# A change to a kernel

A Trainium2 kernel in Tile. Each change is traced through the code before it is run; then its result is given, and at the end why.

## The inputs

From the reference program:

~~~python
D_MODEL = 1024
BATCH = 1
SEQ = 512
DEPTH = 2
N_MIXERS = 3
HEAD_DIM = 64
DIFF_HEADS = D_MODEL // (2 * HEAD_DIM)
ATTN_QBLOCK = 128
DIL_HEADS = D_MODEL // HEAD_DIM
DIL_PATTERNS = ((128, 1), (512, 4), (2048, 16))
DIL_QBLOCK = 64
RWKV_HEADS = D_MODEL // HEAD_DIM
DECAY_LORA = 64
AAA_LORA = 64
GATE_LORA = 128
MEM_LEN = 256
XATT_HEADS = 4
D_FF = 2816
CONV_WIDTH = 3
ALPHA = (2 * DEPTH) ** 0.25
BETA = (8 * DEPTH) ** -0.25
LN_EPS = 1e-5
GN_EPS = 64e-5
NEG_INF = -1e30
N_A = len(range(0, DEPTH, N_MIXERS))
N_B = len(range(1, DEPTH, N_MIXERS))
N_C = len(range(2, DEPTH, N_MIXERS))
kernel_name = "hybrid_diff_dilated_rwkv7_encoder"
_drawn_inputs = setup_inputs
def setup_inputs(seed: int = 0) -> dict:
    key = jax.random.key(seed)
    keys = iter(jax.random.split(key, 48))
    D, F, H, N = D_MODEL, D_FF, RWKV_HEADS, HEAD_DIM
    G = len(DIL_PATTERNS)
    inv = D ** -0.5
    def normal(shape, scale):
        return jax.random.normal(next(keys), shape, jnp.float32) * scale
    def uniform(shape, lo, hi):
        return jax.random.uniform(next(keys), shape, jnp.float32, lo, hi)
    return {
        "x": normal((BATCH, SEQ, D), 1.0),
        "mem": normal((BATCH, MEM_LEN, D), 1.0),
        "diff_w_qkv": normal((N_A, D, 3 * D), inv),
        "diff_lambda": normal((N_A, 4, HEAD_DIM), 0.1),
        "diff_subln": 1.0 + normal((N_A, 2 * HEAD_DIM), 0.02),
        "diff_w_o": normal((N_A, D, D), inv * BETA),
        "dil_w_qkv": normal((N_B, D, G * 3 * D), inv),
        "dil_w_o": normal((N_B, D, D), inv * BETA),
        "rwkv_mu": uniform((N_C, 2, 6, D), 0.0, 1.0),
        "rwkv_w_rkv": normal((N_C, 3, D, D), inv),
        "rwkv_w0": uniform((N_C, 2, D), -5.0, 0.0),
        "rwkv_w1": normal((N_C, 2, D, DECAY_LORA), inv),
        "rwkv_w2": normal((N_C, 2, DECAY_LORA, D), 0.1 * DECAY_LORA ** -0.5),
        "rwkv_a0": normal((N_C, 2, D), 0.1),
        "rwkv_a1": normal((N_C, 2, D, AAA_LORA), inv),
        "rwkv_a2": normal((N_C, 2, AAA_LORA, D), 0.1 * AAA_LORA ** -0.5),
        "rwkv_g1": normal((N_C, 2, D, GATE_LORA), inv),
        "rwkv_g2": normal((N_C, 2, GATE_LORA, D), GATE_LORA ** -0.5),
        "rwkv_k_k": 0.85 + normal((N_C, 2, D), 0.02),
        "rwkv_k_a": 1.0 + normal((N_C, 2, D), 0.02),
        "rwkv_r_k": normal((N_C, H, N), 0.1),
        "rwkv_gn_g": 1.0 + normal((N_C, D), 0.02),
        "rwkv_gn_b": normal((N_C, D), 0.02),
        "rwkv_w_o": normal((N_C, D, D), inv * BETA),
        "xatt_w_q": normal((DEPTH, D, D), inv),
        "xatt_w_kv": normal((DEPTH, D, 2 * D), inv),
        "xatt_w_o": normal((DEPTH, D, D), inv * BETA),
        "ffn_w_in": normal((DEPTH, D, 2 * F), inv),
        "ffn_conv_w": normal((DEPTH, CONV_WIDTH, F), CONV_WIDTH ** -0.5),
        "ffn_conv_b": normal((DEPTH, F), 0.02),
        "ffn_w_out": normal((DEPTH, F, D), F ** -0.5 * BETA),
        "ln_g": 1.0 + normal((DEPTH, 3, D), 0.02),
        "ln_b": normal((DEPTH, 3, D), 0.02),
    }
def setup_inputs(seed=0):
    import zlib
    import numpy as np
    out = dict(_drawn_inputs(seed))
    spreads = {}
    factors = {'diff_lambda': 8.0, 'diff_subln': 22.925, 'ffn_conv_b': 8.0}
    for name, (base, spread) in spreads.items():
        noise = np.random.default_rng([zlib.crc32(name.encode()), seed]).standard_normal(out[name].shape)
        drawn = base * np.exp(spread * noise) if base else spread * noise
        out[name] = jnp.asarray(drawn.astype(out[name].dtype))
    for name, factor in factors.items():
        out[name] = (out[name] * factor).astype(out[name].dtype)
    return out
~~~

## The kernel

This version passes the check below.

~~~python
from contextlib import ExitStack
import numpy as np
import concourse.bass as bass
import concourse.tile as tile
from concourse import mybir
from concourse._compat import with_exitstack
F32 = mybir.dt.float32
F32R = mybir.dt.float32r
AF = mybir.ActivationFunctionType
ALU = mybir.AluOpType
AX = mybir.AxisListType
D = 1024
SEQ = 512
MEM = 256
FF = 2816
NJ = FF // 128
DH = 8
LH = 16
XH = 4
ALPHA = 4.0 ** 0.25
EPS = 1e-5
NEG = -1e30
LOOK = 4
LEAD = 0.25
V1_AT = 2
def _perm(a):
    n = a.shape[-1]
    return a.reshape(32, 4, 4, n).transpose(2, 1, 0, 3).reshape(SEQ, n)
def _unperm(a):
    n = a.shape[-1]
    return a.reshape(4, 4, 32, n).transpose(2, 1, 0, 3).reshape(SEQ, n)
def _kt(a):
    k, n = a.shape
    return a.reshape(k // 128, 128, n).transpose(1, 0, 2).reshape(128, -1)
def _n_unit(w, u, half):
    return _kt(w[u * 256:(u + 1) * 256, half * 512:(half + 1) * 512])
def _nat_units(w):
    return [_n_unit(w, u, half) for half in range(2) for u in range(w.shape[0] // 256)]
def _out_units(w):
    return [_n_unit(w, u, half) for u in range(w.shape[0] // 256) for half in range(2)]
def _t_unit(w, c0):
    return _kt(w[:, c0:c0 + 128])
def _wall(i):
    u = []
    def cross(l):
        wq, wkv, wo = i["xatt_w_q"][l], i["xatt_w_kv"][l], i["xatt_w_o"][l]
        memT = i["mem"][0].T
        a = [_kt(memT[h * 512:(h + 1) * 512]) for h in range(2)]
        b = [_t_unit(wkv, m * 128) for m in range(8)]
        b += _nat_units(wkv[:, D:])
        b += [_t_unit(wq, m * 128) for m in range(8)]
        return a, b + _out_units(wo)
    def ffn(l):
        wi, wo = i["ffn_w_in"][l], i["ffn_w_out"][l]
        a = []
        for j in range(NJ):
            a += [_t_unit(wi, j * 128), _t_unit(wi, FF + j * 128)]
        return a + _out_units(wo)
    xT = _perm(i["x"][0]).T
    w = i["diff_w_qkv"][0]
    vu = _nat_units(w[:, 2 * D:])
    for n in range(4):
        u += [_kt(xT[n * 256:(n + 1) * 256]), vu[n]]
    for h in range(DH):
        u += [_t_unit(w, h * 128), _t_unit(w, D + h * 128)]
        if h == V1_AT:
            u += vu[4:]
    a, b = cross(0)
    o = _out_units(i["diff_w_o"][0])
    u += o + a + b + ffn(0)
    w = i["dil_w_qkv"][0]
    for p in range(LH // 2):
        for g in range(3):
            for s in range(2):
                u.append(_t_unit(w, (3 * g + s) * D + p * 128))
        v = np.concatenate([w[:, (3 * g + 2) * D + p * 128:(3 * g + 2) * D + (p + 1) * 128]
                            for g in range(3)], axis=1)
        u += [_kt(v[n * 256:(n + 1) * 256]) for n in range(4)]
    a, b = cross(1)
    o = _out_units(i["dil_w_o"][0])
    u += o + a + b + ffn(1)
    return np.concatenate([np.ascontiguousarray(a).ravel() for a in u])
def _tables():
    p = np.arange(SEQ)
    r, s, w = p // 128, (p // 32) % 4, p % 32
    t = 16 * w + 4 * s + r
    s1, w1 = s[:128], w[:128]
    dt = 16 * (w1[:, None] - w1[None]) + 4 * (s1[:, None] - s1[None])
    full = np.concatenate([-np.abs(dt - dr) for dr in range(-3, 4)], axis=1)
    dil = np.zeros((128, 4, 768), np.float32)
    uu = 4 * w1 + s1
    for q in range(4):
        d0 = np.abs(t[q * 128:(q + 1) * 128, None] - t[None])
        dil[:, q, :512] = np.where(d0 <= 64, -d0, NEG)
        d1 = np.abs(uu[:, None] - uu[None])
        dil[:, q, 512:640] = np.where(d1 <= 64, -4 * d1, NEG)
        d2 = np.abs(w1[:, None] - w1[None])
        dil[:, q, 640:] = np.where(s1[:, None] == s1[None], -16 * d2, NEG)
    return full.astype(np.float32), dil.astype(np.float32).reshape(128, -1), np.eye(128, dtype=np.float32)
@with_exitstack
def encoder(ctx: ExitStack, tc: tile.TileContext, wall, xin, lam, subln, conv, lngb, tabf, tabd, eye, out):
    nc = tc.nc
    PS = bass.MemoryType.PSUM
    const = ctx.enter_context(tc.tile_pool(name="const", bufs=1))
    acts = ctx.enter_context(tc.tile_pool(name="acts", bufs=2))
    wp = ctx.enter_context(tc.tile_pool(name="wp", bufs=6))
    st = ctx.enter_context(tc.tile_pool(name="st", bufs=4))
    dram = ctx.enter_context(tc.tile_pool(name="dram", bufs=1, space=bass.MemoryType.DRAM))
    pa = ctx.enter_context(tc.tile_pool(name="pa", bufs=2, space=PS))
    ident = const.tile([128, 128], F32, name="ident")
    mhalf = const.tile([128, 4], F32, name="mhalf")
    nc.vector.memset(mhalf, -0.5)
    state = {"off": 0, "n": 0}
    plan, queue = [], []
    def fetch(n):
        raw = wp.tile([128, 1024], F32, tag="raw", name=f"raw{state['n']}", bufs=3)
        o = state["off"]
        nc.sync.dma_start(raw[:, :n], wall[o:o + 128 * n].rearrange("(p n) -> p n", n=n))
        state["off"] = o + 128 * n
        state["n"] += 1
        return raw
    def split(n):
        raw = fetch(n)
        hi = wp.tile([128, 1024], F32R, tag="whi", name=f"whi{state['n']}")
        lo = wp.tile([128, 1024], F32R, tag="wlo", name=f"wlo{state['n']}")
        nc.scalar.copy(hi[:, :n], raw[:, :n])
        nc.vector.tensor_tensor(lo[:, :n], raw[:, :n], hi[:, :n].bitcast(F32), op=ALU.subtract)
        return hi, lo
    def expect(*items):
        plan.extend(items)
    def pump(k):
        while plan and len(queue) < k:
            if callable(plan[0]):
                if not plan[0]():
                    break
                plan.pop(0)
            else:
                queue.append(split(plan.pop(0)))
    def unit():
        pump(1 + LOOK)
        return queue.pop(0)
    def evac(ps, hi, lo, scale=None):
        if scale is None:
            nc.scalar.copy(hi, ps)
            nc.vector.tensor_tensor(lo, ps, hi.bitcast(F32), op=ALU.subtract)
        else:
            nc.scalar.mul(hi, ps, scale)
            nc.vector.scalar_tensor_tensor(lo, ps, scale, hi.bitcast(F32), op0=ALU.mult, op1=ALU.subtract)
    pe = {"now": 0.0}
    due = []
    def tick(dt):
        pe["now"] += dt
        while due and due[0][0] <= pe["now"]:
            due.pop(0)[1]()
    def flush():
        while due:
            due.pop(0)[1]()
    def mm3(ps, ah, al, bh, bl, start, stop):
        nc.tensor.matmul(ps, ah, bh, start=start, stop=False)
        nc.tensor.matmul(ps, ah, bl, start=False, stop=False)
        nc.tensor.matmul(ps, al, bh, start=False, stop=stop)
        n = 1
        for d in ps.shape[1:]:
            n *= d
        tick(max(3 * 216 * n // 512, 324))
    def bank(pool, tag):
        return pool.tile([128, 512], F32, tag=tag, name="ps_" + tag)
    def sl(k, n=128):
        return slice(k * n, k * n + n)
    def t_proj(ps, act, n=SEQ):
        xh, xl = act
        wh, wl = unit()
        for k in range(8):
            mm3(ps[:, :n], wh[:, sl(k)], wl[:, sl(k)], xh[:, k, :n], xl[:, k, :n], k == 0, k == 7)
            yield 3 * 216 * n // 512
    class Halves:
        def __init__(self, pss, act):
            self.pss, self.act = pss, act
            self.us = [unit() for _ in pss]
            self.half(0)
        def half(self, hf):
            xh, xl = self.act
            t = sl(hf, 256)
            for (wh, wl), ps in zip(self.us, self.pss):
                for k in range(8):
                    mm3(ps[:, t], wh[:, sl(k)], wl[:, sl(k)], xh[:, k, t], xl[:, k, t], k == 0, k == 7)
    def run(gen):
        for _ in gen:
            pass
    def take(gen, t):
        while t > 0:
            d = next(gen, None)
            if d is None:
                break
            t -= d
    def weave(main, fills, lead):
        cur, spent = 0, 0.0
        for pos in main:
            while cur < min(int(pos), len(fills)):
                run(fills[cur][0])
                cur, spent = cur + 1, 0.0
            while cur < len(fills):
                gen, total = fills[cur]
                goal = (pos + lead - cur) * total
                d = 0
                while spent < goal and d is not None:
                    d = next(gen, None)
                    spent += d or 0
                if d is not None:
                    break
                cur, spent = cur + 1, 0.0
        for gen, _ in fills[cur:]:
            run(gen)
    def new_act(name):
        h = acts.tile([128, 8, 512], F32R, tag="ah", name=name + "h")
        l = acts.tile([128, 8, 512], F32R, tag="al", name=name + "l")
        return h, l
    class OutNorm:
        def __init__(self, ln, nk, ktile):
            self.ln, self.nk, self.ktile = ln, nk, ktile
            self.acc, self.us, self.done = {}, {}, set()
        def part(self, u, q, hf):
            wh, wl = self.us[u][hf]
            for j in range(2):
                k = 2 * u + j
                ah, al = self.ktile(k)
                t, w = sl(q), sl(j, 512)
                mm3(self.acc[q][hf], ah[:, t], al[:, t], wh[:, w], wl[:, w], k == 0, k == self.nk - 1)
                yield 648
            self.done.add((u, q, hf))
        def load(self, u):
            if u not in self.us:
                self.us[u] = (unit(), unit())
        def early(self, q, banks):
            self.acc[q] = banks()
            for u in range(3):
                self.load(u)
                for hf in range(2):
                    yield from self.part(u, q, hf)
        def finish(self, banks, first, res, last, turns, lead_in):
            ln, nu = self.ln, self.nk // 2
            with ExitStack() as c:
                tp = c.enter_context(tc.tile_pool(name=f"tail{ln}", bufs=1, reuse_waits="tile"))
                gb = tp.tile([128, 2, D], F32, name="gb")
                nc.scalar.dma_start(gb, bass.AP(lngb.tensor, lngb.offset + ln * 2 * D, [[0, 128], [D, 2], [1, D]]))
                xs = [tp.tile([128, D], F32, name=f"xs{q}") for q in range(4)]
                for q in range(4):
                    nc.scalar.dma_start(xs[q], res[sl(q), :])
                ynext, act = None, None
                if not last:
                    ynext = dram.tile([SEQ, D], F32, name=f"y{ln}")
                    act = new_act(f"x{ln}")
                def left(u, q, hf):
                    if (u, q, hf) not in self.done:
                        run(self.part(u, q, hf))
                for group in first:
                    us, qs = group
                    for u in us:
                        self.load(u)
                    for q in qs:
                        if q not in self.acc:
                            self.acc[q] = banks(q)
                    for u in us:
                        for hf in range(2):
                            for q in qs:
                                left(u, q, hf)
                for u in range(nu):
                    self.load(u)
                ready = 0.0
                for q in range(4):
                    for hf in range(2):
                        for u in range(nu):
                            left(u, q, hf)
                    self.norm(q, xs[q], gb, out if last else ynext)
                    if not last:
                        ready = max(ready, pe["now"]) + 5200
                        for n in range(2):
                            due.append((ready + 700 * n,
                                        lambda q=q, n=n, x=xs[q]: self.turn(q, n, x, act, turns(q))))
                led = lead_in(act)
                flush()
                return act, ynext, led
        def norm(self, q, xs, gb, dst):
            sm = st.tile([128, 6], F32, name="sm6", tag="sm6")
            for hf in range(2):
                f = sl(hf, 512)
                nc.vector.scalar_tensor_tensor(xs[:, f], xs[:, f], ALPHA, self.acc[q][hf],
                                               op0=ALU.mult, op1=ALU.add, accum_out=sm[:, hf:hf + 1])
            nmu, ss, ve, rs = (sm[:, n:n + 1] for n in range(2, 6))
            nc.vector.tensor_scalar(nmu, sm[:, 0:1], sm[:, 1:2], -1.0 / D, op0=ALU.add, op1=ALU.mult)
            sq = st.tile([128, D], mybir.dt.bfloat16, name="sq", bufs=1)
            nc.scalar.activation(sq, xs, AF.Square, bias=nmu, accum_out=ss)
            nc.vector.tensor_scalar(ve, ss, 1.0 / D, EPS, op0=ALU.mult, op1=ALU.add)
            nc.gpsimd.tensor_tensor(rs, ve, mhalf[:, 0:1], op=ALU.pow)
            for n in range(2):
                f = sl(n, 512)
                nc.vector.scalar_tensor_tensor(xs[:, f], xs[:, f], nmu, gb[:, 0, f], op0=ALU.add, op1=ALU.mult)
                nc.vector.scalar_tensor_tensor(xs[:, f], xs[:, f], rs, gb[:, 1, f], op0=ALU.mult, op1=ALU.add)
                nc.scalar.dma_start(dst[sl(q), f], xs[:, f])
        def turn(self, q, n, xs, act, where):
            tps = bank(*where).rearrange("p (a b) -> p a b", b=128)
            for k in range(4):
                nc.tensor.transpose(tps[:, k, :], xs[:, sl(n * 4 + k)], ident)
            pe["now"] += 440
            d = (slice(None), sl(n, 4), sl(q))
            evac(tps, act[0][d], act[1][d])
    def mem_load(mt):
        if mt is None:
            return False
        for n in range(2):
            raw = fetch(1024)
            f = sl(n, 4)
            evac(raw, mt[0][:, f, :].rearrange("p a b -> p (a b)"), mt[1][:, f, :].rearrange("p a b -> p (a b)"))
        return True
    def mem_keys(mt, kv, ms):
        for m in ms:
            ps = bank(pa, "a")
            run(t_proj(ps, mt, MEM))
            evac(ps[:, :MEM], kv[0][:, m, :], kv[1][:, m, :])
    def mem_values(mt, kv, pz):
        mh, ml = mt
        for hf in range(2):
            pss = [bank(pz, "o") for q in range(2)]
            for u in range(4):
                wh, wl = unit()
                for q in range(2):
                    for j in range(2):
                        k = 2 * u + j
                        w = sl(j, 512)
                        mm3(pss[q], mh[:, k, sl(q)], ml[:, k, sl(q)], wh[:, w], wl[:, w], k == 0, k == 7)
            for q in range(2):
                evac(pss[q], kv[2][:, q, sl(hf, 512)], kv[3][:, q, sl(hf, 512)])
    def stack_q(ps, q0, q1, s0, s1):
        a, b = slice(0, 64), slice(64, 128)
        nc.scalar.mul(q0[a, :], ps[a, :], s0)
        nc.scalar.mul(q1[b, :], ps[b, :], s1)
        nc.vector.scalar_tensor_tensor(q0[b, :], ps[a, :], s0, q0[a, :].bitcast(F32), op0=ALU.mult, op1=ALU.subtract)
        nc.vector.scalar_tensor_tensor(q1[a, :], ps[b, :], s1, q1[b, :].bitcast(F32), op0=ALU.mult, op1=ALU.subtract)
    def stack_k(ps, k0, k1, kl):
        a, b = slice(0, 64), slice(64, 128)
        nc.scalar.copy(k0[a, :], ps[a, :])
        nc.scalar.copy(k1[b, :], ps[b, :])
        nc.vector.tensor_tensor(kl[a, :], ps[a, :], k0[a, :].bitcast(F32), op=ALU.subtract)
        nc.vector.tensor_tensor(kl[b, :], ps[b, :], k1[b, :].bitcast(F32), op=ALU.subtract)
        nc.scalar.copy(k0[b, :], ps[a, :])
        nc.scalar.copy(k1[a, :], ps[b, :])
    def stacked_scores(S, c, t, qs, ks, kl):
        h = sl(c, 64)
        nc.tensor.matmul(S, qs[c][:, t], ks[c], start=True, stop=False)
        nc.tensor.matmul(S, qs[c][h, t], kl[h, :], start=False, stop=True)
    def diff_attention(act, oT, pz, vp, ap, on_):
        V = vp.tile([128, 4, D], F32, name="V")
        tab = vp.tile([128, 896], F32, name="tabf")
        sub = vp.tile([128, 128], F32, name="sub")
        lm = vp.tile([128, 4, 64], F32, name="lm")
        lp = vp.tile([128, 2, 64], F32, name="lp")
        ls = vp.tile([128, 4], F32, name="ls")
        nlam = vp.tile([128, 1], F32, name="nlam")
        def vproj0():
            pss = [bank(pa, "a") if q < 2 else bank(pz, "o") for q in range(4)]
            xh, xl = act
            for u in range(4):
                raw = fetch(1024)
                f = sl(u, 2)
                evac(raw, xh[:, f, :].rearrange("p a b -> p (a b)"), xl[:, f, :].rearrange("p a b -> p (a b)"))
                wh, wl = split(1024)
                for q in range(4):
                    for j in range(2):
                        k = 2 * u + j
                        w = sl(j, 512)
                        mm3(pss[q], xh[:, k, sl(q)], xl[:, k, sl(q)], wh[:, w], wl[:, w], k == 0, k == 7)
            for q in range(4):
                (nc.scalar.copy if q % 2 else nc.vector.tensor_copy)(V[:, q, 0:512], pss[q])
        def vproj1():
            us = [unit() for _ in range(4)]
            for q in range(4):
                ps = bank(pa, "a")
                for k in range(8):
                    wh, wl = us[k // 2]
                    w = sl(k % 2, 512)
                    mm3(ps, act[0][:, k, sl(q)], act[1][:, k, sl(q)], wh[:, w], wl[:, w], k == 0, k == 7)
                    yield 648
                (nc.scalar.copy if q % 2 else nc.vector.tensor_copy)(V[:, q, 512:1024], ps)
        qk = {}
        def proj(h):
            sc = 0.125 * 2.0 ** (h + 1)
            ps = bank(pa, "a")
            yield from t_proj(ps, act)
            q = [ap.tile([128, 512], F32R, tag=f"q{c}", name="q") for c in range(2)]
            stack_q(ps, q[0], q[1], sc, sc)
            ps = bank(pa, "a")
            yield from t_proj(ps, act)
            k = [ap.tile([128, 512], F32R, tag=f"k{c}", name="k") for c in range(3)]
            stack_k(ps, *k)
            qk[h] = q, k[:2], k[2]
            if h == V1_AT:
                yield from vproj1()
        def scores(h, q):
            slope = 2.0 ** -(h + 1)
            es = []
            sm = st.tile([128, 2], F32, name="sm")
            for c in range(2):
                S = bank(pz, "s")
                stacked_scores(S, c, sl(q), *qk[h])
                u = ap.tile([128, 512], F32, tag=f"u{c}", name="u")
                m = st.tile([128, 1], F32, tag=f"m{c}", name="m")
                nc.vector.tensor_tensor_reduce(out=u, in0=S, in1=tab[:, (3 - q) * 128:(7 - q) * 128],
                                               scale=-slope, scalar=3.0e38, op0=ALU.add, op1=ALU.min, accum_out=m)
                nc.scalar.activation(u, u, AF.Exp, bias=m, scale=-1.0, accum_out=sm[:, c:c + 1])
                es.append(u)
            rc = st.tile([128, 2], F32, name="rc")
            nc.vector.reciprocal(rc, sm)
            nc.vector.tensor_scalar_mul(rc[:, 1:2], rc[:, 1:2], nlam)
            nc.vector.tensor_scalar_mul(es[0], es[0], rc[:, 0:1])
            nc.vector.scalar_tensor_tensor(es[0], es[1], rc[:, 1:2], es[0], op0=ALU.mult, op1=ALU.add)
            return es[0]
        def turn(p):
            tp = bank(pz, "t").rearrange("p (a b) -> p a b", b=128)
            for k in range(4):
                nc.tensor.transpose(tp[:, k, :], p[:, sl(k)], ident)
            PT = ap.tile([128, 4, 128], F32, tag="PT", name="PT")
            nc.scalar.copy(PT, tp)
            return PT
        def values(h, q, PT, on):
            o = bank(pz, "o")[:, :128]
            for k in range(4):
                nc.tensor.matmul(o, PT[:, k, :], V[:, k, sl(h)], start=k == 0, stop=k == 3)
            sq = ap.tile([128, 128], F32, tag="sq", name="sq")
            ss = st.tile([128, 2], F32, name="ss")
            nc.scalar.activation(sq, o, AF.Square, accum_out=ss[:, 0:1])
            nc.vector.tensor_scalar(ss[:, 1:2], ss[:, 0:1], 1.0 / 128, EPS, op0=ALU.mult, op1=ALU.add)
            rr = st.tile([128, 1], F32, name="rr")
            nc.gpsimd.tensor_tensor(rr, ss[:, 1:2], mhalf[:, 0:1], op=ALU.pow)
            nc.vector.scalar_tensor_tensor(on[:, q, :], o, rr, sub, op0=ALU.mult, op1=ALU.mult)
        def close(h, on):
            tp = bank(pz, "t")
            for q in range(4):
                nc.tensor.transpose(tp[:, sl(q)], on[:, q, :], ident)
            evac(tp, oT[0][:, h, :], oT[1][:, h, :])
        late = on_.early(1, lambda: [bank(pz, "s") for _ in range(2)])
        def main():
            n = 4 * DH
            P, PT, on = {}, {}, {}
            for i in range(n + 3):
                seg = min(i // 4, DH - 1)
                base = (i - 4 * seg) / (4.0 if seg < DH - 1 else 6.0)
                step = 1.0 / 12 if seg < DH - 1 else 1.0 / 18
                yield seg + base
                if i < n:
                    P[i] = scores(i // 4, i % 4)
                else:
                    take(late, 2000)
                yield seg + base + step
                if 0 <= i - 1 < n:
                    PT[i - 1] = turn(P.pop(i - 1))
                yield seg + base + 2 * step
                j = i - 2
                if 0 <= j < n:
                    if j % 4 == 0:
                        on[j // 4] = ap.tile([128, 4, 128], F32, tag="on", name="on")
                    values(j // 4, j % 4, PT.pop(j), on[j // 4])
                j = i - 3
                if 0 <= j < n and j % 4 == 3:
                    close(j // 4, on.pop(j // 4))
        vproj0()
        nc.scalar.dma_start(tab, tabf)
        nc.scalar.dma_start(ident, eye)
        nc.scalar.dma_start(sub, bass.AP(subln.tensor, subln.offset, [[0, 128], [1, 128]]))
        nc.scalar.dma_start(lm, bass.AP(lam.tensor, lam.offset, [[0, 128], [64, 4], [1, 64]]))
        nc.vector.tensor_scalar_mul(sub, sub, 0.8)
        nc.vector.tensor_tensor(lp[:, 0, :], lm[:, 0, :], lm[:, 1, :], op=ALU.mult)
        nc.vector.tensor_tensor(lp[:, 1, :], lm[:, 2, :], lm[:, 3, :], op=ALU.mult)
        nc.vector.reduce_sum(ls[:, 0:2], lp, axis=AX.X)
        nc.scalar.activation(ls[:, 2:4], ls[:, 0:2], AF.Exp)
        nc.vector.scalar_tensor_tensor(nlam, ls[:, 3:4], -0.2, ls[:, 2:3], op0=ALU.add, op1=ALU.subtract)
        run(proj(0))
        weave(main(), [(proj(h + 1), 10368 * (3 if h + 1 == V1_AT else 1)) for h in range(DH - 1)]
              + [(on_.early(0, lambda: [bank(pa, "a") for _ in range(2)]), 7776)], LEAD)
        run(late)
    def dil_attention(act, oT, pools, vp, ap, on_, led):
        tab = vp.tile([128, 4, 768], F32, name="tabd")
        nc.scalar.dma_start(tab.rearrange("p a b -> p (a b)"), tabd)
        NP = LH // 2
        qkv = {}
        def place(p, g, s, ps):
            sc = [0.125 * 2.0 ** ((2 * p + c + 1) / 2.0) for c in range(2)]
            if g == 0 and s == 0:
                q = [ap.tile([128, 512], F32R, tag=f"q{c}", name="q") for c in range(2)]
                stack_q(ps, q[0], q[1], sc[0], sc[1])
                return q
            if g == 0:
                k = [ap.tile([128, 512], F32R, tag=f"k{c}", name="k") for c in range(3)]
                stack_k(ps, *k)
                return k
            f = ap.tile([128, 512], F32, tag=f"f{g}{s}", name="f")
            if s == 0:
                for c in range(2):
                    nc.scalar.mul(f[sl(c, 64), :], ps[sl(c, 64), :], sc[c])
            else:
                nc.vector.tensor_copy(f, ps)
            return f
        led.half(1)
        led = [place(0, n // 2, n % 2, ps) for n, ps in enumerate(led.pss)]
        psS, pt = pools()
        def proj(p):
            r = led if p == 0 else []
            for n in range(len(r), 6):
                ps = bank(pa, "a")
                yield from t_proj(ps, act)
                r.append(place(p, n // 2, n % 2, ps))
            us = [unit() for _ in range(4)]
            V = ap.tile([128, 4, 384], F32, tag="V", name="V")
            for q in range(4):
                ps = bank(pa, "a")[:, :384]
                for k in range(8):
                    wh, wl = us[k // 2]
                    w = sl(k % 2, 384)
                    mm3(ps, act[0][:, k, sl(q)], act[1][:, k, sl(q)], wh[:, w], wl[:, w], k == 0, k == 7)
                    yield 486
                (nc.scalar.copy if q % 2 else nc.vector.tensor_copy)(V[:, q, :], ps)
            qkv[p] = r, V
        def scores(p, q, c):
            (q0, k0, q1, k1, q2, k2), V = qkv[p]
            t, b = sl(q), sl(c, 64)
            S = psS.tile([128, 1024], F32, tag="s", name="S")
            stacked_scores(S[:, :512], c, t, q0, k0[:2], k0[2])
            nc.tensor.matmul(S[:, 512:640], q1[b, t], k1[b, t], start=True, stop=True)
            nc.tensor.matmul(S[:, 640:768], q2[b, t], k2[b, t], start=True, stop=True)
            u = ap.tile([128, 768], F32, tag="u", name="u", bufs=2)
            m = st.tile([128, 1], F32, tag="m", name="m")
            slope = 2.0 ** (-(2 * p + c + 1) / 2.0)
            nc.vector.tensor_tensor_reduce(out=u, in0=S[:, :768], in1=tab[:, q, :], scale=-slope,
                                           scalar=3.0e38, op0=ALU.add, op1=ALU.min, accum_out=m)
            sm = st.tile([128, 2], F32, name="sm")
            nc.scalar.activation(u, u, AF.Exp, bias=m, scale=-1.0, accum_out=sm[:, 0:1])
            nc.vector.reciprocal(sm[:, 1:2], sm[:, 0:1])
            nc.vector.tensor_scalar_mul(u, u, sm[:, 1:2])
            return u
        def turn(u, PT, n):
            tp = bank(pt, "t")[:, :384].rearrange("p (a b) -> p a b", b=128)
            for k in range(3):
                nc.tensor.transpose(tp[:, k, :], u[:, sl(3 * n + k)], ident)
            (nc.vector.tensor_copy if n else nc.scalar.copy)(PT[:, sl(n, 3), :], tp)
        def values(p, q, PTs):
            V = qkv[p][1]
            o = bank(pt, "t")[:, :128]
            for n in range(6):
                for c in range(2):
                    vt = n if n < 4 else q
                    vc = (0 if n < 4 else n - 3) * 128 + c * 64
                    nc.tensor.matmul(o[sl(c, 64), :], V[:, vt, vc:vc + 64], PTs[c][:, n, :],
                                     start=n == 0, stop=n == 5)
            evac(o, oT[0][:, p, sl(q)], oT[1][:, p, sl(q)])
        def two_banks():
            ps = psS.tile([128, 1024], F32, tag="s", name="S")
            return ps[:, :512], ps[:, 512:]
        late = on_.early(1, two_banks)
        def main():
            for p in range(NP):
                for q in range(4):
                    yield p + q / 4.0
                    us = []
                    for c in range(2):
                        us.append(scores(p, q, c))
                        yield p + (q + 0.04 + 0.36 * c) / 4.0
                    PTs = []
                    for c in range(2):
                        PT = ap.tile([128, 6, 128], F32, tag="PT", name="PT", bufs=4)
                        if p == NP - 1 and q == 3:
                            take(late, 1900 if c == 0 else 600)
                        for n in range(2):
                            turn(us[c], PT, n)
                            yield p + (q + 0.4 + 0.06 * (2 * c + n + 1)) / 4.0
                        PTs.append(PT)
                    yield p + (q + 0.8) / 4.0
                    if p == NP - 1 and q == 3:
                        take(late, 1300)
                    values(p, q, PTs)
        run(proj(0))
        weave(main(), [(proj(p + 1), 46656) for p in range(NP - 1)]
              + [(on_.early(0, lambda: [bank(pa, "a") for _ in range(2)]), 7776)], LEAD)
        run(late)
        return two_banks, pt
    def cross_attention(act, kv, oT, pz, ap, on_):
        kh, kl, vh, vl = kv
        qs = {}
        def proj(h):
            qh = ap.tile([128, 2, 512], F32R, tag="xqh", name="xqh")
            ql = ap.tile([128, 2, 512], F32R, tag="xql", name="xql")
            for n in range(2):
                ps = bank(pa, "a")
                yield from t_proj(ps, act)
                evac(ps, qh[:, n, :], ql[:, n, :], 0.0625)
            qs[h] = qh, ql
        def scores(h, q):
            qh, ql = qs[h]
            t = sl(q)
            S = bank(pz, "s")[:, :MEM]
            for e in range(2):
                m = 2 * h + e
                mm3(S, qh[:, e, t], ql[:, e, t], kh[:, m, :], kl[:, m, :], e == 0, e == 1)
            mx = st.tile([128, 1], F32, tag="m", name="mx")
            nc.vector.reduce_max(mx, S, axis=AX.X, negate=True)
            e_ = ap.tile([128, MEM], F32, tag="e", name="e", bufs=4)
            sm = st.tile([128, 2], F32, name="sm")
            nc.scalar.activation(e_, S, AF.Exp, bias=mx, scale=1.0, accum_out=sm[:, 0:1])
            nc.vector.reciprocal(sm[:, 1:2], sm[:, 0:1])
            nc.vector.tensor_scalar_mul(e_, e_, sm[:, 1:2])
            return e_
        def values(h, PT):
            for e in range(2):
                o = bank(pz, "o")
                for k in range(2):
                    cc = slice(h * 256 + e * 128, h * 256 + e * 128 + 128)
                    mm3(o, vh[:, k, cc], vl[:, k, cc], PT[0][:, k, :], PT[1][:, k, :], k == 0, k == 1)
                evac(o, oT[0][:, 2 * h + e, :], oT[1][:, 2 * h + e, :])
        late = on_.early(1, lambda: [bank(pz, "s") for _ in range(2)])
        def main():
            n = 4 * XH
            es, tp, PT = {}, None, {}
            for i in range(n + 3):
                seg = min(i // 4, XH - 1)
                base = (i - 4 * seg) / (4.0 if seg < XH - 1 else 6.0)
                step = 1.0 / 8 if seg < XH - 1 else 1.0 / 12
                yield seg + base
                if i < n:
                    es[i] = scores(i // 4, i % 4)
                else:
                    take(late, 2000)
                yield seg + base + step
                j = i - 1
                if 0 <= j < n:
                    h, q = j // 4, j % 4
                    if q == 0:
                        PT[h] = [ap.tile([128, 2, 512], F32R, tag="PT" + x, name="PT" + x) for x in "hl"]
                    if q % 2 == 0:
                        tp = bank(pz, "t").rearrange("p (a b) -> p a b", b=256)
                    e_ = es.pop(j)
                    for k in range(2):
                        nc.tensor.transpose(tp[:, k, sl(q % 2)], e_[:, sl(k)], ident)
                    if q % 2 == 1:
                        f = sl(q // 2, 256)
                        evac(tp, PT[h][0][:, :, f], PT[h][1][:, :, f])
                j = i - 2
                if 0 <= j < n and j % 4 == 3:
                    values(j // 4, PT.pop(j // 4))
        run(proj(0))
        weave(main(), [(proj(h + 1), 10368) for h in range(XH - 1)]
              + [(on_.early(0, lambda: [bank(pa, "a") for _ in range(2)]), 7776)], LEAD)
        run(late)
    def ffn(l, act, pz, hs, led):
        with ExitStack() as c:
            gp = c.enter_context(tc.tile_pool(name=f"gp{l}", bufs=2, reuse_waits="tile"))
            cw = gp.tile([128, NJ, 4], F32, name="cw", bufs=1)
            nc.scalar.dma_start(cw, conv[l])
            def tail(j, pg, pv):
                g = gp.tile([128, 512], F32, tag="g", name="g")
                nc.scalar.activation(g, pg, AF.Identity, bias=cw[:, j, 3:4], scale=cw[:, j, 1:2])
                for w, dst, src in ((2, (0, 384), 128), (2, (384, 480), 32), (2, (480, 511), 1),
                                    (0, (128, 512), 0), (0, (32, 128), 384), (0, (1, 32), 480)):
                    n = dst[1] - dst[0]
                    d = g[:, dst[0]:dst[1]]
                    nc.vector.scalar_tensor_tensor(d, pg[:, src:src + n], cw[:, j, w:w + 1], d,
                                                   op0=ALU.mult, op1=ALU.add)
                nc.scalar.activation(g, g, AF.Gelu)
                h = gp.tile([128, 512], F32, tag="h", name="h")
                nc.vector.tensor_tensor(h, g, pv, op=ALU.mult)
                hi, lo = hs(j)
                nc.scalar.copy(hi, h)
                nc.vector.tensor_tensor(lo, h, hi.bitcast(F32), op=ALU.subtract)
            led.half(1)
            pss = led.pss
            tail(0, pss[0], pss[1])
            tail(1, pss[2], pss[3])
            for j in range(2, NJ):
                pg, pv = bank(pa, "a"), bank(pz, "o")
                run(t_proj(pg, act))
                run(t_proj(pv, act))
                tail(j, pg, pv)
    def others(name):
        return tc.tile_pool(name=name, bufs=2, space=PS, reuse_waits="tile")
    ctx.enter_context(tc.manual_schedule(engines={mybir.EngineType.PE}))
    act = new_act("x")
    res = xin
    mems = [{}, {}]
    U = [1024] * 8
    for l in range(2):
        if l == 0:
            expect(*U, *U, *([1024] * 4))
        else:
            for p in range(LH // 2):
                expect(*([1024] * 6 + [768] * 4))
        expect(*U, lambda m=mems[l]: mem_load(m.get("mt")))
        expect(*U, *U, *U, *U, *([1024] * (3 * NJ)))
    for l in range(2):
        mt_kv = mems[l]
        oT = new_act(f"o{l}")
        o_ = oT
        on = OutNorm(3 * l, 8, lambda k, o_=o_: (o_[0][:, k, :], o_[1][:, k, :]))
        with ExitStack() as cz:
            c2, c3 = ExitStack(), ExitStack()
            def memory():
                kvp = c2.enter_context(tc.tile_pool(name=f"kv{l}", bufs=1, reuse_waits="tile"))
                kv = [kvp.tile([128, 8, MEM] if n < 2 else [128, 2, D], F32R, name=f"kv{n}") for n in range(4)]
                mp = c3.enter_context(tc.tile_pool(name=f"mp{l}", bufs=1, reuse_waits="tile"))
                mt_kv["mt"] = [mp.tile([128, 8, MEM], F32R, name="m" + x) for x in "hl"]
                return kv
            if l == 0:
                pz = cz.enter_context(others("pz0"))
                with ExitStack() as c:
                    vp = c.enter_context(tc.tile_pool(name="vp0", bufs=1, reuse_waits="tile"))
                    ap = c.enter_context(tc.tile_pool(name="ap0", bufs=2, reuse_waits="tile"))
                    diff_attention(act, oT, pz, vp, ap, on)
                kv = memory()
                act, res, _ = on.finish(lambda q: [bank(pz, "t" if q == 2 else "o") for _ in range(2)],
                                        [((0,), (2, 3))], res, False,
                                        lambda q: (pa, "a") if q == 0 else (pz, "s"),
                                        lambda a: mem_keys(mt_kv["mt"], kv, range(3)))
            else:
                with ExitStack() as cp:
                    def pools():
                        cpz.close()
                        return cp.enter_context(others("psS")), cp.enter_context(others("pt"))
                    with ExitStack() as c:
                        vp = c.enter_context(tc.tile_pool(name="vp1", bufs=1, reuse_waits="tile"))
                        ap = c.enter_context(tc.tile_pool(name="ap1", bufs=2, reuse_waits="tile"))
                        two, pt = dil_attention(act, oT, pools, vp, ap, on, led)
                    kv = memory()
                    act, res, _ = on.finish(lambda q: two() if q == 2 else [bank(pt, "t") for _ in range(2)],
                                            [((0,), (2, 3))], res, False, lambda q: (pa, "a"),
                                            lambda a: mem_keys(mt_kv["mt"], kv, range(3)))
                pz = cz.enter_context(others("pz1"))
            with c3:
                mem_keys(mt_kv["mt"], kv, range(3, 8))
                mem_values(mt_kv["mt"], kv, pz)
            oT = new_act(f"c{l}")
            o2 = oT
            on = OutNorm(3 * l + 1, 8, lambda k, o_=o2: (o_[0][:, k, :], o_[1][:, k, :]))
            with ExitStack() as c:
                ap = c.enter_context(tc.tile_pool(name=f"xa{l}", bufs=2, reuse_waits="tile"))
                cross_attention(act, kv, oT, pz, ap, on)
            act, res, led = on.finish(lambda q: [bank(pz, "t" if q == 2 else "o") for _ in range(2)],
                                      [((0,), (2, 3))], res, False,
                                      lambda q: (pa, "a") if q == 0 else (pz, "s"),
                                      lambda a: Halves([bank(pa, "a"), bank(pz, "o"), bank(pa, "a"), bank(pz, "o")], a))
            c2.close()
            with ExitStack() as c:
                fp = c.enter_context(tc.tile_pool(name=f"ff{l}", bufs=1, reuse_waits="tile"))
                f8 = new_act(f"f{l}")
                g8 = [fp.tile([128, NJ - 8, 512], F32R, name="g" + x) for x in "hl"]
                def hs(j, f8=f8, g8=g8):
                    return tuple(x[:, j, :] for x in f8) if j < 8 else tuple(x[:, j - 8, :] for x in g8)
                ffn(l, act, pz, hs, led)
                where = [(pa, "a"), (pz, "s"), (pz, "t"), (pz, "o")]
                first = [((0, 1), (1, 2)), ((0, 1), (0, 3))] + [((u,), (1, 2, 0, 3)) for u in range(2, 8)]
                act, res, led = OutNorm(3 * l + 2, NJ, hs).finish(
                    lambda q: [bank(*where[q]) for _ in range(2)], first, res, l == 1,
                    lambda q: where[q] if q < 2 else (pz, "s"),
                    lambda a: Halves([bank(pa, "a"), bank(pa, "a"), bank(pz, "t"), bank(pz, "t")], a) if a else None)
            if l == 0:
                cpz = cz.pop_all()
def kernel(**inputs):
    import concourse.bacc as _bacc
    import concourse.tile as _tile
    from concourse import mybir as _mybir
    from concourse.bass_utils import run_bass_kernel_spmd as _run
    i = {k: np.asarray(v) for k, v in inputs.items()}
    tabf, tabd, eye = _tables()
    cw = np.concatenate([i["ffn_conv_w"], i["ffn_conv_b"][:, None]], axis=1)
    ins = {
        "wall": _wall(i),
        "x": _perm(i["x"][0]),
        "lam": i["diff_lambda"][0],
        "subln": i["diff_subln"],
        "conv": cw.reshape(2, 4, NJ, 128).transpose(0, 3, 2, 1),
        "lngb": np.stack([i["ln_g"].reshape(6, D), i["ln_b"].reshape(6, D)], axis=1),
        "tabf": tabf,
        "tabd": tabd,
        "eye": eye,
    }
    nc = _bacc.Bacc("TRN2", target_bir_lowering=False, num_devices=1)
    arrays, args = {}, []
    for name, a in ins.items():
        a = np.ascontiguousarray(a)
        arrays[f"in_{name}_dram"] = a
        args.append(nc.dram_tensor(f"in_{name}_dram", a.shape, _mybir.dt.from_np(a.dtype), kind="ExternalInput").ap())
    args.append(nc.dram_tensor("out_0_dram", (SEQ, D), F32, kind="ExternalOutput").ap())
    with _tile.TileContext(nc) as tc:
        encoder(tc, *args)
    r = _run(nc, [arrays], core_ids=[0])
    return np.ascontiguousarray(_unperm(r.results[0]["out_0_dram"])).reshape(1, SEQ, D)
~~~

## The check

Each version is built for the chip and then run in the instruction-level simulator with its race detector on. The run must end, and the outputs must be finite and agree with the reference within bounds. A version can fail by a data race, a semaphore race, a deadlock, NaN or inf, wrong values, a read of memory that it has not written, or a refusal by the build. The simulator fills memory that was never written with NaN and refuses most reads of bytes that still belong to an earlier tile. Tile gives a tile its slot at its first write; tiles of one tag take their slots in the order in which the code first writes them, while other ready work may be reordered; a deadlock over slots is found when the kernel is built. The race detector takes semaphore waits and drains, with what follows from them, as order. Queue order serves between TensorE's matmuls and transposes, except in the row-tile case below; on another engine it does not order a compute instruction's write after an earlier compute instruction's read, whatever the distance. It also counts as data races, when nothing orders them, two engines on one PSUM bank and 32-partition quadrant, reads included; two matmuls from different row tiles of one tiling mode into one bank and quadrant; and two Pool instructions in which different Q7 cores both read or both write the same 16 partitions, the cores being counted from each operand's start partition. A wait on an engine's compute instruction covers its earlier compute instructions. Most reads of SBUF or PSUM bytes last written under another tensor's name are refused, padding included.

## Change 1, to the kernel above

~~~diff
--- before.py
+++ after.py
@@ -21,8 +21,11 @@
 EPS = 1e-5
 NEG = -1e30
 LOOK = 4
-LEAD = 0.25
+LEAD = 0.15
+LEADF = 0.35
+LEADX = 0.3
 V1_AT = 2
+PUMP = (0, 1, 2, 4)
 def _perm(a):
     n = a.shape[-1]
     return a.reshape(32, 4, 4, n).transpose(2, 1, 0, 3).reshape(SEQ, n)
@@ -37,7 +40,12 @@
 def _nat_units(w):
     return [_n_unit(w, u, half) for half in range(2) for u in range(w.shape[0] // 256)]
 def _out_units(w):
-    return [_n_unit(w, u, half) for u in range(w.shape[0] // 256) for half in range(2)]
+    nu = w.shape[0] // 256
+    return [_n_unit(w, u, half) for u, half in _out_order(nu)]
+def _out_order(nu):
+    if nu > 4:
+        return [(u, half) for u in range(nu) for half in range(2)]
+    return [(u, half) for half in range(2) for u in range(nu - 1)] + [(nu - 1, 0), (nu - 1, 1)]
 def _t_unit(w, c0):
     return _kt(w[:, c0:c0 + 128])
 def _wall(i):
@@ -112,6 +120,7 @@
     nc.vector.memset(mhalf, -0.5)
     state = {"off": 0, "n": 0}
     plan, queue = [], []
+    look = {"n": LOOK}
     def fetch(n):
         raw = wp.tile([128, 1024], F32, tag="raw", name=f"raw{state['n']}", bufs=3)
         o = state["off"]
@@ -137,7 +146,7 @@
             else:
                 queue.append(split(plan.pop(0)))
     def unit():
-        pump(1 + LOOK)
+        pump(1 + look["n"])
         return queue.pop(0)
     def evac(ps, hi, lo, scale=None):
         if scale is None:
@@ -219,8 +228,9 @@
         def __init__(self, ln, nk, ktile):
             self.ln, self.nk, self.ktile = ln, nk, ktile
             self.acc, self.us, self.done = {}, {}, set()
+            self.order = _out_order(nk // 2)
         def part(self, u, q, hf):
-            wh, wl = self.us[u][hf]
+            wh, wl = self.us[u, hf]
             for j in range(2):
                 k = 2 * u + j
                 ah, al = self.ktile(k)
@@ -228,14 +238,14 @@
                 mm3(self.acc[q][hf], ah[:, t], al[:, t], wh[:, w], wl[:, w], k == 0, k == self.nk - 1)
                 yield 648
             self.done.add((u, q, hf))
-        def load(self, u):
-            if u not in self.us:
-                self.us[u] = (unit(), unit())
+        def load(self, u, hf):
+            while (u, hf) not in self.us:
+                self.us[self.order.pop(0)] = unit()
         def early(self, q, banks):
             self.acc[q] = banks()
-            for u in range(3):
-                self.load(u)
-                for hf in range(2):
+            for hf in range(2):
+                for u in range(3):
+                    self.load(u, hf)
                     yield from self.part(u, q, hf)
         def finish(self, banks, first, res, last, turns, lead_in):
             ln, nu = self.ln, self.nk // 2
@@ -253,30 +263,30 @@
                 def left(u, q, hf):
                     if (u, q, hf) not in self.done:
                         run(self.part(u, q, hf))
-                for group in first:
-                    us, qs = group
+                look["n"] = 0
+                for us, qs in first:
                     for u in us:
-                        self.load(u)
+                        self.load(*u)
                     for q in qs:
                         if q not in self.acc:
                             self.acc[q] = banks(q)
                     for u in us:
-                        for hf in range(2):
-                            for q in qs:
-                                left(u, q, hf)
-                for u in range(nu):
-                    self.load(u)
+                        for q in qs:
+                            left(u[0], q, u[1])
                 ready = 0.0
                 for q in range(4):
                     for hf in range(2):
                         for u in range(nu):
+                            self.load(u, hf)
                             left(u, q, hf)
                     self.norm(q, xs[q], gb, out if last else ynext)
+                    pump(PUMP[q])
                     if not last:
                         ready = max(ready, pe["now"]) + 5200
                         for n in range(2):
                             due.append((ready + 700 * n,
                                         lambda q=q, n=n, x=xs[q]: self.turn(q, n, x, act, turns(q))))
+                look["n"] = LOOK
                 led = lead_in(act)
                 flush()
                 return act, ynext, led
@@ -475,7 +485,7 @@
         nc.vector.scalar_tensor_tensor(nlam, ls[:, 3:4], -0.2, ls[:, 2:3], op0=ALU.add, op1=ALU.subtract)
         run(proj(0))
         weave(main(), [(proj(h + 1), 10368 * (3 if h + 1 == V1_AT else 1)) for h in range(DH - 1)]
-              + [(on_.early(0, lambda: [bank(pa, "a") for _ in range(2)]), 7776)], LEAD)
+              + [(on_.early(0, lambda: [bank(pa, "a") for _ in range(2)]), 7776)], LEADF)
         run(late)
     def dil_attention(act, oT, pools, vp, ap, on_, led):
         tab = vp.tile([128, 4, 768], F32, name="tabd")
@@ -646,7 +656,7 @@
                     values(j // 4, PT.pop(j // 4))
         run(proj(0))
         weave(main(), [(proj(h + 1), 10368) for h in range(XH - 1)]
-              + [(on_.early(0, lambda: [bank(pa, "a") for _ in range(2)]), 7776)], LEAD)
+              + [(on_.early(0, lambda: [bank(pa, "a") for _ in range(2)]), 7776)], LEADX)
         run(late)
     def ffn(l, act, pz, hs, led):
         with ExitStack() as c:
@@ -713,7 +723,7 @@
                     diff_attention(act, oT, pz, vp, ap, on)
                 kv = memory()
                 act, res, _ = on.finish(lambda q: [bank(pz, "t" if q == 2 else "o") for _ in range(2)],
-                                        [((0,), (2, 3))], res, False,
+                                        [(((0, 0), (1, 0)), (2, 3))], res, False,
                                         lambda q: (pa, "a") if q == 0 else (pz, "s"),
                                         lambda a: mem_keys(mt_kv["mt"], kv, range(3)))
             else:
@@ -727,7 +737,7 @@
                         two, pt = dil_attention(act, oT, pools, vp, ap, on, led)
                     kv = memory()
                     act, res, _ = on.finish(lambda q: two() if q == 2 else [bank(pt, "t") for _ in range(2)],
-                                            [((0,), (2, 3))], res, False, lambda q: (pa, "a"),
+                                            [(((0, 0), (1, 0)), (2, 3))], res, False, lambda q: (pa, "a"),
                                             lambda a: mem_keys(mt_kv["mt"], kv, range(3)))
                 pz = cz.enter_context(others("pz1"))
             with c3:
@@ -740,7 +750,7 @@
                 ap = c.enter_context(tc.tile_pool(name=f"xa{l}", bufs=2, reuse_waits="tile"))
                 cross_attention(act, kv, oT, pz, ap, on)
             act, res, led = on.finish(lambda q: [bank(pz, "t" if q == 2 else "o") for _ in range(2)],
-                                      [((0,), (2, 3))], res, False,
+                                      [(((0, 0), (1, 0)), (2, 3))], res, False,
                                       lambda q: (pa, "a") if q == 0 else (pz, "s"),
                                       lambda a: Halves([bank(pa, "a"), bank(pz, "o"), bank(pa, "a"), bank(pz, "o")], a))
             c2.close()
@@ -752,7 +762,8 @@
                     return tuple(x[:, j, :] for x in f8) if j < 8 else tuple(x[:, j - 8, :] for x in g8)
                 ffn(l, act, pz, hs, led)
                 where = [(pa, "a"), (pz, "s"), (pz, "t"), (pz, "o")]
-                first = [((0, 1), (1, 2)), ((0, 1), (0, 3))] + [((u,), (1, 2, 0, 3)) for u in range(2, 8)]
+                first = [(us, qs) for us in [((0, 0), (0, 1), (1, 0), (1, 1))] for qs in ((1, 2), (0, 3))]
+                first += [(((u, 0), (u, 1)), (1, 2, 0, 3)) for u in range(2, 8)]
                 act, res, led = OutNorm(3 * l + 2, NJ, hs).finish(
                     lambda q: [bank(*where[q]) for _ in range(2)], first, res, l == 1,
                     lambda q: where[q] if q < 2 else (pz, "s"),
~~~

### Trace

1. Hunks in order.
 - Constants: `LEAD` 0.25→0.15, new `LEADF`, `LEADX`, `PUMP`.
 - `_out_units` follows `_out_order`, so the wall layout of the three-way [D, D] output weights changes.
 - `look` replaces `LOOK` inside `unit`.
 - `OutNorm` keys `us` by (u, hf), keeps `self.order`, and loads one unit at a time (tags whi/wlo, 6 slots).
 - `early` runs hf outer, u inner.
 - `finish` uses `look["n"] = 0`, new `first` groups, lazy loads, and `pump(PUMP[q])`.
 - Diff attention weaves with 0.35 and cross attention with 0.3; dilated attention inherits 0.15.
 - Three `first` lists are rewritten, and so is the FFN one.

2. Does the data order match the consumer? For a [1024, 1024] weight nu=4, so `_out_order` gives (0,0),(1,0),(2,0),(0,1),(1,1),(2,1),(3,0),(3,1). `OutNorm` with nk=8 builds `_out_order(4)`, the same list. For the FFN, `w.shape[0] // 256` = 2816/256 = 11 and nk//2 = 11; both take the old sequential branch. Each unit stays 1024 wide, so the plan sizes and offsets are unchanged. `_nat_units` is untouched. `self.us[self.order.pop(0)] = unit()` labels each popped unit by its wall position.

3. Is the new tuple syntax right? `[(((0, 0), (1, 0)), (2, 3))]` unpacks as us=((0,0),(1,0)), qs=(2,3). `self.load(*u)` passes (u, hf); `left(u[0], q, u[1])` passes (u, q, hf). The FFN comprehension yields the same four units for (1,2) and then (0,3), and then pairs for u=2..7. All well formed.

4. Accumulation order within each bank: start at k==0, stop at k == self.nk - 1.
 - q=0 and q=1: `early` does u=0,1,2 for hf 0, then for hf 1; `finish` adds u=3 to each.
 - q=2: `first` does u=0,1 of hf 0; the loop adds u=2,3 of hf 0, then u=0..3 of hf 1. q=3 is alike.
 - FFN: u=0..7 in groups, then 8, 9, 10.
 Every group starts at u=0 and ends at the last u. Each half has its own 2 KiB bank (the dilated S tile spans two), so a start in one half clears no bits of the other; by the Trainium skill's page on PSUM, clearing covers only the bank holding the output.

5. Slot deadlock on whi/wlo? TensorE order is manual, so a matmul that needs a seventh unit must follow the last reader of an earlier one. `early` loads six: (0..2,0) and (0..2,1). These fill all slots. In `finish`, `first` needs only (0,0) and (1,0), already held, and their q=2,3 uses come next; q=0,1 used them in `early`. Both units are thus free. Then q=0, hf=0, u=3 loads (3,0) as unit 7, in the slot of (0,0); hf=1, u=3 loads (3,1) as unit 8, in the slot of (1,0). Both needed releases precede in TensorE order. Unit 9 waits for (2,0), last read at q=3, and its first matmul is in `lead_in`, after q=3. No cycle.

6. FFN slots: units 0 and 1 hold four, then pairs are released after all four q. In the final loop at q=0, `load(8,0)` pops one, `load(9,0)` pops (8,1),(9,0), `load(10,0)` pops (9,1),(10,0), and `load(10,1)` pops the last. Six are held, exactly six slots, with earlier ones free. Next-layer splits wait until q=3 and are used only in `Halves`.

7. Lookahead and `mem_load`. At the last attention `early` load the queue keeps (3,0),(3,1), because `mem_load(None)` returns False and breaks the pump. `memory()` sets `mt` before `finish`. With look 0, `pump(1)` finds a nonempty queue both times. After q=0, `pump(0)` does nothing. After q=1, `pump(1)` runs `mem_load` (two fetches, in wall order right after the output weights), pops it, and splits one key unit. q=2 makes two and q=3 makes four. So `mt` is written before `mem_keys` reads it. In cross attention the queue holds two extra FFN units after q=0, fewer than before. At the last layer the plan is empty and `led` is None.

8. Could the later first write of `acc[2][1]` and `acc[3][1]` take slots in a bad order? They are now first written at q=2 and q=3. Tags t and o have no other new tile until `lead_in`; due turns use pa "a" for q=0 and pz "s" for the rest, or pa "a" throughout in the dilated case. The two slots per tag suffice.

9. Do turns of q=0,1 precede `Halves.half(0)`, which reads act columns 0:256? With T0 at norm 0: T1 = T0+2592, and the q=1 turns are due at T0+10400 and T0+11100. The q=2 remainder was 6 parts × 1296 = 7776, and it is now (2,0),(3,0) and four of hf 1, also six. q=3 adds 7776, ending beyond T0+18144. Both have fired. For the FFN the remainders are also six parts per q: q=1 turns are due by T0+13676, with q=3 ending at T0+23328. No read of unwritten act.

10. Leads. Too small: `weave` forces fills below int(pos) to finish, so `qk[h]`, `qkv[p]` and `qs[h]` exist on use, even at 0.15. Too large: proj(h+1) rewrites the q slot of head h-1. Before scores(h-1, 3) at pos h-0.25, lead 0.35 gives 0.10 of the fill: 1037 of 10368, or 3110 of 31104 for the V1 fill; the q projection ends at 5184, so `stack_q` and the third pa bank come later. Cross attention has 0.05, 518 of 10368. Neither blocks TensorE ahead of the scores.

11. The last fill `early(0)` takes both pa banks after the last proj is complete; nothing else uses pa until `finish`. Does `late` meet missing units? Diff: pos 7.667+0.35 finishes the fill. Cross: 3.667+0.3 gives goal about 7517, met by the twelfth step. Dilated: 7.85+0.15 gives about 7776, also the twelfth step. Even a shortfall would be served by the shared `order` in `load`. A generator suspended after its twelfth matmul group is exhausted by a later goal inside `weave`, so `done` is complete before `finish` and no part is repeated.

12. Weighing. No new operand kind, engine or allocation appears. The riskiest new access is the (3,0) unit taking the slot of (0,0) while TensorE is in manual order; the line `first` = `[(((0, 0), (1, 0)), (2, 3))]`, which exhausts two held units before the loop, closes it. Wall order and turn timing agree. The forecast is a pass, with residual doubt about slot release in the builder.

Verdict before the run: it passes the check (chance of passing: 88 in 100).

### Result

The version read memory that it had not written, or went out of bounds.

~~~text
RuntimeError: Attempt to read data for sbuf tensor c0h_3151 (id: 570) accessed memory that's potentially conflicting with
  - o0h_79 (line 224, id: 10)
~~~

## Trying a fix

The message says a read of `c0h`, cross attention's output in layer 0, met bytes still held by `o0h`, the earlier tile of tag `ah`. The likely reader is `on_.early(0, ...)`. In `early`, u=2 reads k=4,5, written by `values(2)` at i=13, after the yield of 3 + 1/6 + 1/12 = 3.25. There `weave` has goal (0.25 + 0.3) * 7776 = 4277, so seven steps of 648 run. With `hf` outermost, steps five and six are u=2, before that write. Even lead 0.25 runs six, so the loop order set it off. A repair must put u=2 after `values(2)`: u outermost makes it steps nine to twelve and, unlike a smaller `LEADX`, keeps the leads; `load` keeps the new wall order. In diff and dilated attention, k=0..5 are written in time.

~~~diff
--- before.py
+++ after.py
@@ -244,6 +244,6 @@
         def early(self, q, banks):
             self.acc[q] = banks()
-            for hf in range(2):
-                for u in range(3):
+            for u in range(3):
+                for hf in range(2):
                     self.load(u, hf)
                     yield from self.part(u, q, hf)
~~~

At 3.25 the seven steps now touch only u=0 and u=1, written by i=9. The ninth step needs a goal above 5184, first met at 3.4167 with 5573, after `values(2)`. Loading (0,1) also pops (1,0) and (2,0), so four units are held early and six at the end, as many as `whi` has slots. Each bank still starts at u=0. The residual doubt is a later fault hidden by this one. Chance of passing: 88 in 100.

The patched version passed the check.

The run confirms that the `u` loop outside the `hf` loop ends the stale read; the patched version was not run on a chip. The patch cures the order and needs no explicit wait: with `values(2)` traced before the read, Tile makes the read wait for the write. It gives up the half-first order of parts inside `early`, so the fourth unit is needed at the third step instead of the seventh. The half-first wall order and all three leads stay. The printed code shows no other place to mend.

## Why change 1 failed

The deciding rule is the check's own: most reads of bytes that still belong to an earlier tile are refused, a matmul's among them. Before the change, `early` ran u outermost, so k=4 was the ninth step and came after `values(2)`. With `hf` outermost the fifth step already runs at pos 3.083. A chip would be harmed too: TensorE would multiply the old contents into `acc[0][0]`, and `done` keeps the part from being repeated.

The trace in hindsight. No step asked who writes the `ktile(k)` operands before `early` reads them. Step 4 listed "`early` does u=0,1,2 for hf 0, then for hf 1" but tested only start, stop and the banks that a start clears. Step 10 tested the larger cross lead for slots alone ("Cross attention has 0.05, 518 of 10368"). Step 11 computed the cross goal of 7517 at 3.667, yet used it only to ask whether the fill ends in time, never whether it starts too soon. Step 12 then named a slot as the riskiest access.

The two other attentions stay safe by their indices: dilated `values(5)` precedes its fill, and diff `close(5)`, traced just after the yield at 6.667 where its fill takes its first step, precedes the step that reads k=4. In the patched version that is the ninth step; even as the fifth it would need pos above 6.983.

Recounted, steps 5 and 6 hold, and so does the conclusion of step 9. Its FFN figure leaves out the two 440 that the q=0 turns add to `pe["now"]`: the q=1 turns are due by T0+14556, not T0+13676, still before q=3 ends, which the turns likewise move past T0+23328.

To carry over. When a change reorders a woven fill's loop or raises its lead, recompute for each operand tile the position at which the fill first reads it, and compare that with the point in `main` where it is written. Checking slots and the fill's end is not enough.
